# A change to a kernel

A Trainium2 kernel in raw Bass. Each change is traced through the code before it is run; then its result is given, and at the end why.

## The inputs

From the reference program:

~~~python
D_MODEL = 2048
BATCH = 1
SEQ = 256
DEPTH = 2
N_A_LAYERS = DEPTH // 2
N_B_LAYERS = DEPTH - N_A_LAYERS
SSM_WIDTH = D_MODEL // 2
SSM_GROUP = 16
SSM_GROUPS = SSM_WIDTH // SSM_GROUP
SSM_STATE = 64
DT_MIN = 0.001
DT_MAX = 0.1
N_HEADS = 16
HEAD_DIM = 128
N_KV_HEADS = 4
HEADS_PER_KV = N_HEADS // N_KV_HEADS
ATTN_WIDTH = N_HEADS * HEAD_DIM
KV_WIDTH = N_KV_HEADS * HEAD_DIM
N_BRANCH = 3
CMP_BLOCK = 32
CMP_STRIDE = 16
SEL_BLOCK = 64
N_SELECT = 16
WINDOW = 512
Q_BLOCK = 64
B_IN_WIDTH = ATTN_WIDTH * (1 + N_BRANCH) + N_BRANCH * N_HEADS
LN_EPS = 1e-5
DEEPNORM_ALPHA = (2 * DEPTH) ** 0.25
DEEPNORM_BETA = (8 * DEPTH) ** -0.25
MASK_VALUE = -1e30
FORCE_SCORE = 1e6
N_RET_HEADS = D_MODEL // (2 * HEAD_DIM)
N_NA_HEADS = D_MODEL // (2 * HEAD_DIM)
N_DIFF_HEADS = D_MODEL // (2 * HEAD_DIM)
N_X_HEADS = 4
X_HEAD_DIM = 128
N_MEM = 256
GRID_W = 64
NA_WIN_ROWS = 8
NA_WIN_COLS = 16
RET_CHUNK = 128
ATTN_BLOCK = 128
FFN_HIDDEN = -((-8 * D_MODEL) // (3 * 256)) * 256
def setup_inputs(seed=0):
    out = dict(first_inputs(seed))
    for name, value in second_inputs(seed + 1).items():
        if name != "x":
            out[name + "_2"] = value
    return out
def setup_inputs(seed=0):
    import zlib
    import numpy as np
    out = dict(_drawn_inputs(seed))
    spreads = {}
    factors = {'a_lam_re': 64.0,
     'a_lam_im': 48.056,
     'a_log_dt': 50.376,
     'a_b_re': 64.0,
     'a_b_im': 64.0,
     'a_c_re': 64.0,
     'a_c_im': 64.0,
     'a_b_glu': 8.0,
     'cmp_pos_k': 8.0,
     'cmp_pos_v': 8.0,
     'norm_xattn_g_2': 8.0,
     'norm_mem_g_2': 8.0,
     'norm_ffn_g_2': 2.766,
     'ret_out_g_2': 5.851,
     'na_q_g_2': 8.0,
     'na_k_g_2': 8.0,
     'na_rpb_2': 3.428,
     'diff_q_g_2': 7.781,
     'diff_k_g_2': 5.177,
     'lambda_k2_2': 3.317,
     'diff_out_g_2': 5.717,
     'xq_g_2': 8.0,
     'xk_g_2': 8.0}
    for name, (base, spread) in spreads.items():
        noise = np.random.default_rng([zlib.crc32(name.encode()), seed]).standard_normal(out[name].shape)
        drawn = base * np.exp(spread * noise) if base else spread * noise
        out[name] = jnp.asarray(drawn.astype(out[name].dtype))
    for name, factor in factors.items():
        out[name] = (out[name] * factor).astype(out[name].dtype)
    return out
~~~

## The kernel

This version passes the check below. Parts that the changes do not touch are left out, as marked.

~~~python
import math
from itertools import chain as join
from contextlib import ExitStack
import numpy as np
import concourse.bass as bass
from concourse import mybir
F32 = mybir.dt.float32
F32R = mybir.dt.float32r
ALU = mybir.AluOpType
ACT = mybir.ActivationFunctionType
AX_X = mybir.AxisListType.X
P = 128
D = 2048
T = 256
# ... lines 15 to 21 left out
SSM_TILES = 8
STATES = 64
GROUP = 16
NH = 16
DH = 128
# ... lines 27 to 36 left out
XH = 4
# ... lines 38 to 40 left out
DEPTH = 2
# ... lines 42 to 46 left out
ROUND = 1.5 * 2.0 ** 23
# ... lines 48 to 61 left out
        self.eng, self.sem, self.n = eng, sem, 0
    def add(self, ins):
        ins.then_inc(self.sem, 1)
        self.n += 1
    def settle(self):
        self.eng.wait_ge(self.sem, self.n)
class Dense:
    def __init__(self, plan, src, kt, cols, blocks, chunks, style, iters=1, hidden=False, joined=False):
        self.src, self.kt, self.cols, self.blocks, self.style = src, kt, cols, blocks, style
# ... lines 71 to 79 left out
    def pair(self, c):
# ... lines 81 to 93 left out
def program(nc, a, out):
    ctx = ExitStack()
    with ctx:
# ... lines 97 to 100 left out
        def sem(name):
            return ctx.enter_context(nc.semaphore(name))
# ... lines 103 to 126 left out
        mem_v = sb("mem_v", P, DEPTH, MT, XH * DH)
        score = sb("score", P, 2, 512)
        probT = sb("probT", P, 2, 512)
        ident = sb("ident", P, P)
# ... lines 131 to 133 left out
        earlier = sb("earlier", P, MT, T)
        later = causal
        time_row = earlier[:, 0, :]
        ssm = causal[:, :, :].rearrange("p m t -> p (m t)").rearrange("p (k j) -> p k j", j=32)
        cmp_mask = sb("cmp_mask", P, MT, NCMP)
        row_ok = sb("row_ok", P, MT)
        state_half = sb("state_half", P, 2)
# ... lines 141 to 144 left out
        colsA = sb("colsA", P, P)
# ... lines 146 to 173 left out
        psA = ps("psA", P, 2, 512)
        psB = ps("psB", P, 512)
        psC = ps("psC", P, 512)
        turn_banks = [psA[:, 0, :], psA[:, 1, :], psB[:, :], psC[:, :]]
        def area(at, *shape):
            n = int(np.prod(shape))
            v = arena[:, at:at + n]
            if len(shape) == 2:
                return v.rearrange("p (a b) -> p a b", a=shape[0])
            if len(shape) == 3:
                return v.rearrange("p (a b c) -> p a b c", a=shape[0], b=shape[1])
            return v
        hs = area(10752, MT, D)
# ... lines 187 to 197 stand in the diff
        ln_out = area(4608, 4, 2, T)
        kcT = area(0, KVH + 1, T)
        vcT = area(1280, KVH + 1, T)
        ksT = area(2560, KVH, T)
        kwT = area(3584, KVH, T)
        v_slc = area(4608, MT, 512)
        v_win = area(5632, MT, 512)
        qT = area(6656, NH // 2, T)
        zT = area(8704, NH // 2, T)
        gate_w = area(8704, FT, NGATE)
        gate_T = area(8704, T)[0:NGATE, :]
        oT = area(10752, NH, T)
        rqT, rkT, rgT = (area(2048 * k, H8, T) for k in range(3))
        rv = area(6144, MT, H8 * DH)
        nqT, nkT, nv = area(12288, H8, T), rkT, rv
        table = area(8192, H8, 2 * T)
        dqT, dkT = area(0, NH, T), area(4096, NH, T)
        alibi = [area(12288 + 512 * k, MT, T) for k in range(2)]
        dv = area(8192, MT, D)
        xqT = area(0, XH, T)
        silu_g, hid_f, up_left = (ffn_tmp[:, k, :, :] for k in range(3))
        A_RE, A_IM, A_DT, A_D, A_BGLU = 0, 32, 64, 96, 104
# ... lines 220 to 253 left out
            sem("scores_ready"), sem("scores_biased"), sem("max_ready"), sem("exp_ready"))
        probs_ready, probs_turned, probT_ready, o_ready, o_used = (
            sem("probs_ready"), sem("probs_turned"), sem("probT_ready"), sem("o_ready"), sem("o_used"))
# ... lines 257 to 262 stand in the diff
        phase_ready, trig_ready, bu_ready, bu_read = (
            sem("s5_phase_ready"), sem("s5_trig_ready"), sem("s5_bu_ready"), sem("s5_bu_read"))
        h_ready, y_ready, y_summed, gelu_done, glu_mixed = (
# ... lines 266 to 380 left out
        for part in (*nsa[0], *nsa[1], na, xat[0], dif, xat[1]):
# ... lines 382 to 409 left out
        for part in (norm_mem, norm_ret, norm_na, norm_x[0], norm_c, norm_do, norm_x[1]):
# ... lines 411 to 448 left out
        def await_chunk(eng, ph, c):
            eng.wait_ge(drained[ph.pair(c)], (ph.chunk0 + c) // 2 + 1)
        def await_turn(eng, call):
            eng.wait_ge(turned_l, FT * (call + 1))
        def take_left(act, ph, i, c, dst):
            act.wait_ge(blocks_done, ph.blocks_before(i, c, ph.blocks))
            first = 2 * ph.pair(c)
            act.copy(dst, acc[:, first:first + 2, 0:T]).then_inc(left_out, 1)
# ... lines 457 to 462 left out
        def drain_chunk(eng, ph, i, c, fn):
# ... lines 464 to 468 left out
            fn(i, c, src).then_inc(drained[ph.pair(c)], 1)
# ... lines 470 to 572 left out
        def _(pool):
# ... lines 574 to 594 left out
            for h in range(2):
                chain.add(pool.memset(state_half[STATES * h:STATES * (h + 1), h:h + 1], 1.0))
            chain.settle()
            chain.add(pool.affine_select(out=group_quarter[:, :, :], in_=group_quarter[:, :, :],
                                         compare_op=ALU.is_ge, fill=0.0, base=0,
                                         pattern=[[-GROUP, 2], [-2 * GROUP, 4]], channel_multiplier=1))
            chain.settle()
            chain.add(pool.affine_select(out=group_quarter[:, :, :], in_=group_quarter[:, :, :],
                                         compare_op=ALU.is_ge, fill=0.0, base=GROUP - 1,
                                         pattern=[[GROUP, 2], [2 * GROUP, 4]], channel_multiplier=-1))
# ... lines 605 to 622 left out
            chain.add(pool.iota(time_row, [[1, T]], base=0, channel_multiplier=0,
# ... lines 624 to 627 left out
            for k, name in enumerate(("a_b_re", "a_b_im")):
                pool.dma_start(b_raw[:, k, :].rearrange("p (j c) -> p j c", c=GROUP),
                               a[name][0].rearrange("(j h) q c -> (h q) j c", h=2)).then_inc(b_landed, 16)
            for k, name in enumerate(("a_c_re", "a_c_im")):
                pool.dma_start(c_raw[:, k, :].rearrange("p (f q) -> p f q", q=STATES),
                               a[name][0].rearrange("(f g) c q -> (g c) f q", f=8)).then_inc(b_landed, 16)
            pool.dma_start(rpb_pad[:, GRID - WIN_C:GRID - WIN_C + RPB_C],
# ... lines 635 to 646 stand in the diff
            def phase(q):
                i, j = s5_pair(q)
                sin, cos = s5_sin[q % 2], s5_cos[q % 2]
# ... lines 650 to 664 stand in the diff
            pool.wait_ge(c_signed, 1)
            pool.wait_ge(bbar_ready, 1)
            widen(0)
# ... lines 668 to 675 left out
            def load_ln(l):
                for k, name in enumerate(("ln_g", "ln_b")):
# ... lines 678 to 719 left out
        def _(pe):
# ... lines 721 to 741 left out
            def turn_chunk(call, ph, i, c):
                j = i * ph.body + c
                pe.wait_ge(drained[ph.pair(c)], ph.pair_uses(i, c) + 1)
# ... lines 745 to 780 left out
            def one_block(ph, i, c, b, turn_call=None, splits=(), hidden_before=None, late=None, tiles=None):
                xH, xL = inputs_at.get(id(ph), (actH, actL))
                if b == 0 and ph.chunk0 + c >= 2:
                    pe.wait_ge(drained[ph.pair(c)], ph.pair_uses(i, c))
                pair = acc[:, 2 * ph.pair(c):2 * ph.pair(c) + 2, :]
# ... lines 786 to 841 left out
            def glu_half(c, k):
                ph = s5_glu
                if k == 0 and ph.chunk0 + c >= 2:
                    pe.wait_ge(drained[ph.pair(c)], ph.pair_uses(0, c))
# ... lines 846 to 970 left out
            def attend(part):
                for t in range(len(part) + 3):
                    if t < len(part):
# ... lines 974 to 979 left out
                        for m, at, K in spans(u):
                            ins = pe.matmul(psA[:, n % 2, at:at + K], u["q"][:, m * P:(m + 1) * P],
# ... lines 982 to 984 left out
                    if 0 <= t - 1 < len(part):
# ... lines 986 to 990 left out
                        for m, at, K in spans(u):
                            for kt in range(-(-K // P)):
                                w = min(P, K - kt * P)
                                to = kt * T + (0 if "causal" in u and kt == 1 else m * P)
                                ins = pe.transpose(psB[0:w, to:to + P],
                                                   score[:, n % 2, at + kt * P:at + kt * P + w], ident[:, :])
                        ins.then_inc(probs_turned, 1)
                    if 0 <= t - 2 < len(part):
# ... lines 999 to 1006 left out
                        for o in range(u["halves"]):
                            for kt in range(kts):
                                w = min(P, K - kt * P)
                                first = P if "causal" in u and kt == 1 else 0
                                ins = pe.matmul(psC[:, o * T + first:(o + 1) * T], u["v"](kt, o),
# ... lines 1012 to 1020 left out
            second = acc[:, 2 * s5_u.pair(1), :]
            pe.transpose(second[:, 0:P], rowsA[:, :], ident[:, :])
            pe.transpose(second[:, P:2 * P], rowsB[:, :], ident[:, :])
            pe.transpose(second[:, 2 * P:3 * P], rowsC[:, :], ident[:, :]).then_inc(cols_turned, 1)
            u_blocks = block_steps(s5_u, TURN_X)
            next(u_blocks)
            next(u_blocks)
            pe.wait_ge(cols_copied, 3)
# ... lines 1029 to 1065 stand in the diff
                    if q + 1 < HALVES:
                        s5_inputs(q + 1)
                    if q % 2 == 0 and q // 2 + 1 < SSM_TILES:
                        s5_turn(q // 2 + 1)
                    yield
            def mem_turn(l):
                if l == 1:
                    await_chunk(pe, kv_mem[0][1], 0)
                yield from turn_steps(TURN_MEM[l], hs, RMS_MEM)
            items = join(u_blocks, block_steps(s5_z), *(join(mem_turn(l), block_steps(kv_mem[l][0], TURN_MEM[l]),
# ... lines 1076 to 1081 stand in the diff
            s5_outputs(HALVES - 1)
            for c in range(0, s5_glu.body, 2):
                glu_half(c, 0)
# ... lines 1085 to 1091 left out
            for s, (ph, src) in enumerate(zip(cmp_w1, (kcT, vcT))):
# ... lines 1093 to 1095 left out
                for b in range(ph.blocks):
                    n = ph.block0 + b
                    pe.wait_ge(landed[n % SLOTS], 16 * (n // SLOTS + 1))
                    for j in range(16):
                        at = 16 * b + j
                        ins = pe.matmul(psA[:, s, 0:(KVH + 1) * NCMP], ring[:, n % SLOTS, j * P:(j + 1) * P],
# ... lines 1102 to 1109 left out
            pe.matmul(psC[:, 0:2], mean_of[:, :], lam[:, 0:2], start=True, stop=True).then_inc(lam_sum, 1)
            pe.wait_ge(gate_l, 1)
            for k in range(FT):
                pe.matmul(psB[0:NGATE, :].rearrange("p (h t) -> p h t", h=2), gateH[:, k, :], act2[:, k, :, :],
                          start=k == 0, stop=False)
                ins = pe.matmul(psB[0:NGATE, T:2 * T], gateL[:, k, :], actH[:, k, :], start=False, stop=k == FT - 1)
# ... lines 1116 to 1118 left out
            pe.matmul(psC[:, 0:KVH * NCMP], w2[:, 0, :], cmp_hid[:, 0, :], start=True, stop=True)\
# ... lines 1120 to 1122 left out
            for m in range(MT):
                ins = pe.transpose(psB[:, m * NGATE:(m + 1) * NGATE], gate_T[:, m * P:(m + 1) * P],
                                   ident[0:NGATE, 0:NGATE])
# ... lines 1126 to 1240 left out
        def _(act):
# ... lines 1242 to 1259 left out
            def norm_out(call, l):
                for n in range(8 * call, 8 * call + 8):
# ... lines 1262 to 1268 left out
                    if n % 2 == 0:
                        act.wait_ge(ln_filled, 2 * (8 * l + n - 8 * call) + 2)
                        act.copy(actH[:, k:k + 2, :], ln_out[:, n % 4, :, :]).then_inc(ln_high, 1)
# ... lines 1272 to 1281 left out
            def split_weights(slot, split_slot, number, landings, first, halves=(0, 1)):
                act.wait_ge(landed[slot], landings)
                for k in halves:
# ... lines 1285 to 1287 left out
                    act.copy(wH[:, split_slot, cols], ring[:, slot, cols]).then_inc(h_made, 1)
# ... lines 1289 to 1321 left out
            def row_factors(rms):
                act.wait_ge(row_spread, DEFERRED.index(rms) + 1)
                act.copy(row_factor, psA[:, 0, 0:T]).then_inc(row_kept, 1)
# ... lines 1325 to 1344 left out
            def cross_probT(u):
# ... lines 1346 to 1348 left out
                act.copy(probT[:, n % 2, :], psB[:, :]).then_inc(probT_ready, 1)
            def cross_high(l, u):
                act.wait_ge(o_ready, u["n"] + 1)
                act.activation(xoH[:, u["q_head"], :], psC[:, 0:T], ACT.Identity).then_inc(cross_highs, 1)
# ... lines 1353 to 1422 left out
            def attend(part):
                for t in range(len(part) + 3):
# ... lines 1425 to 1433 left out
                    if 0 <= t - 1 < len(part):
# ... lines 1435 to 1441 left out
                        act.copy(probT[0:w, n % 2, 0:size], psB[0:w, 0:size]).then_inc(probT_ready, 1)
# ... lines 1443 to 1452 left out
            def small_numbers():
                act.wait_ge(cols_turned, 1)
                second = acc[:, 2 * s5_u.pair(1), :]
                act.copy(colsA[:, :], second[:, 0:P]).then_inc(cols_copied, 1)
                act.wait_ge(cols_copied, 1)
                act.activation(ssm[:, 0, :], colsA[:, A_DT:A_DT + 32], ACT.Exp).then_inc(step_sizes, 1)
                act.copy(colsB[:, :], second[:, P:2 * P]).then_inc(cols_copied, 1)
                act.copy(colsC[:, :], second[:, 2 * P:3 * P]).then_inc(cols_copied, 1)
                yield
                act.wait_ge(s5_exp, 1)
                act.activation(ssm[:, 1, :], ssm[:, 1, :], ACT.Exp).then_inc(s5_exp, 1)
                act.wait_ge(s5_frac0, 1)
                act.activation(ssm[:, 4, :], ssm[:, 3, :], ACT.Sin, scale=TURN).then_inc(s5_trig0, 1)
                chain.add(act.activation(ssm[:, 5, :], ssm[:, 3, :], ACT.Abs))
                chain.settle()
                act.activation(ssm[:, 5, :], ssm[:, 5, :], ACT.Sin, scale=-TURN, bias=consts[:, 2:3])\
# ... lines 1469 to 1482 left out
                for k in range(2):
                    cols = slice(k * D // 2, (k + 1) * D // 2)
# ... lines 1485 to 1488 left out
            def u_steps():
                numbers = small_numbers()
                next(numbers)
                for _ in block_steps(s5_u, lambda i, c, src: act.activation(
                        uT[:, bass.ds(i * 4 + 2 * c, 2), :], src, ACT.Identity)):
# ... lines 1494 to 1498 left out
            def s5_trig(q):
                sin, cos = s5_sin[q % 2], s5_cos[q % 2]
                act.wait_ge(phase_ready, q + 1)
                act.activation(sin, cos, ACT.Sin, scale=TURN).then_inc(trig_ready, 1)
                chain.add(act.activation(cos, cos, ACT.Abs))
                chain.settle()
                act.activation(cos, cos, ACT.Sin, scale=-TURN, bias=consts[:, 2:3]).then_inc(trig_ready, 1)
# ... lines 1506 to 1511 stand in the diff
                act.activation(g, g, ACT.Gelu_apprx_tanh).then_inc(gelu_done, 1)
            def s5_steps():
# ... lines 1514 to 1519 stand in the diff
                    yield
                    if q + 1 < HALVES:
                        s5_trig(q + 1)
            def mem_v_out(dst):
                return lambda i, c, src: act.activation(dst[:, :, :], src, ACT.Identity)
            def mem_keep(ph, dst):
# ... lines 1526 to 1529 left out
            items = join(
                u_blocks, block_steps(s5_z, lambda i, c, src: act.activation(
                    zT5[:, bass.ds(i * 4 + 2 * c, 2), :], src, ACT.Silu)),
                *(join(turn_steps(TURN_MEM[l], G_MEM + 16 * l), mem_keep(kv_mem[l][0], mem_kT[:, l]),
                       mem_keep(kv_mem[l][1], mem_v[:, l])) for l in range(DEPTH)))
# ... lines 1535 to 1540 stand in the diff
            act.wait_ge(y_ready, HALVES - 1)
            split_piece(S_GELU, 0)
            s5_gelu(1)
            act.wait_ge(gelu_done, 2)
            split_piece(S_GELU, 1)
            drain_chunk(act, kv_mem[1][1], 0, 0, mem_v_out(mem_v[:, 1]))
            def glu_gate(i, c, src):
                for f in range(2):
                    ft = 2 * c + f
                    ins = act.activation(glT[:, ft, :], src[:, f, :], ACT.Sigmoid,
                                         bias=colsA[:, A_BGLU + ft:A_BGLU + ft + 1])
# ... lines 1552 to 1555 left out
            for c, _ in enumerate(block_steps(s5_glu, glu_gate)):
# ... lines 1557 to 1567 left out
            for s, ph in enumerate(cmp_w1):
                dense(kv_slc[s], ksT[:, 2 * s:2 * s + 2, :])
                act.copy(mark[:, s:s + 1], consts[:, 0:1]).then_inc(h_made, 2 * ph.blocks)
                n = ph.block0 + ph.blocks
                split_weights(n % SLOTS, n % SPLIT_SLOTS, n - ph.blocks, 16 * (n // SLOTS + 1), n)
            for s in range(2):
                act.wait_ge(cmp_bias_ready, s + 1)
                act.activation(cmp_hid[:, s, :], psA[:, s, 0:KVH * NCMP], ACT.Gelu_apprx_tanh,
# ... lines 1576 to 1578 left out
            act.copy(gateH[:, :, :], gate_w).then_inc(gate_h, 1)
            dense(kv[0])
            act.wait_ge(lam_sum, 1)
            act.activation(lam[:, 2:4], psC[:, 0:2], ACT.Exp, scale=float(P)).then_inc(lam_exp, 1)
# ... lines 1583 to 1587 left out
            act.copy(gate_T, psB[0:NGATE, 0:T]).then_inc(gate_left, 1)
# ... lines 1589 to 1650 left out
            def silu_gates(i):
                for c in range(2):
                    act.wait_ge(drained[ab_rg.pair(c)], ab_rg.pair_uses(i, c) + 1)
# ... lines 1654 to 1660 left out
            def tail_act(l, turns):
# ... lines 1662 to 1664 left out
                for part, (ffn_in, ffn_out) in enumerate(parts):
# ... lines 1666 to 1669 left out
                    def hidden_high(i):
                        act.wait_ge(drained[ffn_in.pair(1)], ffn_in.pair_uses(i, 1) + 1)
                        act.activation(hidH[:, 2 * i:2 * i + 2, :], hid_f, ACT.Identity).then_inc(hid_h, 1)
                    for i in range(ffn_in.iters):
# ... lines 1674 to 1684 left out
                        wait_past(act, drained[ffn_in.pair(1)], ffn_in.pair_uses(i, 1))
# ... lines 1686 to 1688 left out
                        act.wait_ge(drained[ffn_in.pair(0)], ffn_in.pair_uses(i, 0) + 1)
# ... lines 1690 to 1741 left out
        def _(dve):
# ... lines 1743 to 1785 left out
            def layer_norm(call, l, turn_call):
# ... lines 1787 to 1792 left out
                for n in range(8 * turn_call, 8 * turn_call + 8):
# ... lines 1794 to 1801 left out
                    dve.tensor_tensor(actL[:, k:k + 2, :], full, high.bitcast(F32), ALU.subtract).then_inc(turned_l, 2)
# ... lines 1803 to 1819 left out
            def turn_steps(call, gain=None):
                for n in range(8 * call, 8 * call + 8):
                    dve.wait_ge(turned_h, 2 * n + 2 - 16 * sum(call > at for at in TURN_LN))
                    for f in range(2):
# ... lines 1824 to 1826 left out
                        dve.scalar_tensor_tensor(out=actL[:, k, :], in0=bank, scalar=scale,
                                                 in1=actH[:, k, :].bitcast(F32), op0=ALU.mult,
                                                 op1=ALU.subtract).then_inc(turned_l, 1)
# ... lines 1830 to 1837 left out
            def split(which):
                src, n, high, low = SPLITS[which]
                for k in range(0, n, 4):
                    dve.wait_ge(act_h, split_steps(which) + k // 4 + 1)
                    dve.tensor_tensor(low[:, k:k + 4, :], src[:, k:k + 4, :], high[:, k:k + 4, :].bitcast(F32),
                                      ALU.subtract).then_inc(act_l, 1)
            def split_weights(slot, split_slot, number):
                for k in range(2):
                    cols = slice(k * HALF, (k + 1) * HALF)
                    dve.wait_ge(h_made, number * 2 + (k + 1))
                    dve.tensor_tensor(wL[:, split_slot, cols], ring[:, slot, cols],
                                      wH[:, split_slot, cols].bitcast(F32), ALU.subtract).then_inc(l_made, 1)
# ... lines 1850 to 1861 left out
            def cross_probs(u):
# ... lines 1863 to 1867 left out
                dve.tensor_tensor(s, s, f.unsqueeze(2).to_broadcast([P, MT, T]), ALU.mult).then_inc(probs_ready, 1)
# ... lines 1869 to 1873 left out
            def cross_attention(l, steps, last_stats):
# ... lines 1875 to 1891 left out
                by_row_factor(dst, add_right(dve, xq, 0, 1, dst, dst)).then_inc(drained[xq.pair(1)], 1)
# ... lines 1893 to 1906 left out
            def one_block(ph, i, c, b, fn, then=None, rms=None):
# ... lines 1908 to 1910 left out
                if b == ph.blocks - 1 and ph.joined:
# ... lines 1912 to 1917 left out
                    ins.then_inc(drained[ph.pair(c)], 1)
# ... lines 1919 to 2037 left out
            def residual(ph, factor_, statistics=True, turns=None, beside=None):
                def add(i, c, src):
                    x = xtok[:, :, bass.ts(i * ph.body + c, ph.cols)]
                    if ph.hidden:
                        for m in range(MT):
                            ins = dve.scalar_tensor_tensor(out=x[:, m, :], in0=src[:, m, :], scalar=rstd[:, m:m + 1],
                                                           in1=x[:, m, :], op0=ALU.mult, op1=ALU.add)
                        return ins
                    if factor_ == 1.0:
                        return dve.tensor_tensor(x, x, src, ALU.add)
                    return dve.scalar_tensor_tensor(out=x, in0=x, scalar=factor_, in1=src, op0=ALU.mult,
                                                    op1=ALU.add)
                def chunk_stats(i, c):
                    dve.wait_ge(drained[ph.pair(c)], ph.pair_uses(i, c) + 1)
# ... lines 2052 to 2101 left out
            dve.tensor_copy(rowsA[64:96, :].rearrange("j (h p) -> j h p", h=2),
                            ldt2[64:96, :].unsqueeze(2).to_broadcast([32, 2, STATES])).then_inc(s5_dt, 1)
# ... lines 2104 to 2109 left out
            def small(out_, x, y, op):
                chain.add(dve.tensor_tensor(ssm[:, out_, :], x, y, op))
                chain.settle()
            def scaled_by(out_, x, s1, s2, op0, op1):
                chain.add(dve.tensor_scalar(ssm[:, out_, :], x, s1, s2, op0, op1))
                chain.settle()
            def V(k):
                return ssm[:, k, :]
            def later_numbers():
# ... lines 2119 to 2121 left out
                for k_gain, q_gain, n in ((C_NAK, C_NAQ, 1), (C_DK, C_DQ, 1), (C_XK, C_XQ, 2)):
                    chain.add(dve.scalar_tensor_tensor(
                        out=colsA[:, k_gain:k_gain + n], in0=colsA[:, k_gain:k_gain + n], scalar=SCALE,
                        in1=colsA[:, q_gain:q_gain + n], op0=ALU.mult, op1=ALU.mult))
                chain.add(dve.tensor_tensor(lam[:, 0:1], colsA[:, C_LAM:C_LAM + 1], colsA[:, C_LAM + 1:C_LAM + 2],
# ... lines 2127 to 2129 left out
                dve.tensor_tensor(lam[:, 1:2], colsA[:, C_LAM + 2:C_LAM + 3], colsA[:, C_LAM + 3:C_LAM + 4],
                                  ALU.mult).then_inc(lam_prod, 1)
                dve.tensor_tensor(decay[:, 2, :], decay[:, 0, :], decay[:, 1, :], ALU.max).then_inc(lg_abs, 1)
            def last_numbers():
                dve.wait_ge(lam_exp, 1)
                chain.add(dve.tensor_tensor(lam[:, 4:5], lam[:, 3:4], lam[:, 2:3], ALU.subtract))
# ... lines 2136 to 2140 left out
                chain.add(dve.tensor_tensor(decay[:, 3, :], decay[:, 3, :], decay[:, 2, :], ALU.subtract))
            def small_numbers():
                re, im = colsA[:, A_RE:A_RE + 32], colsA[:, A_IM:A_IM + 32]
                dve.wait_ge(step_sizes, 1)
                dve.tensor_tensor(V(1), re, V(0), ALU.mult).then_inc(s5_exp, 1)
                small(2, im, V(0), ALU.mult)
                scaled_by(6, V(2), 1.0 / TWO_PI, ROUND, ALU.mult, ALU.add)
                scaled_by(6, V(6), ROUND, None, ALU.subtract, ALU.bypass)
                for c in (PI2_A, PI2_B, PI2_C):
                    chain.add(dve.scalar_tensor_tensor(out=V(2), in0=V(6), scalar=-c, in1=V(2), op0=ALU.mult,
                                                       op1=ALU.add))
# ... lines 2152 to 2163 stand in the diff
                chain.add(dve.reciprocal(V(9), V(9)))
                chain.settle()
                small(10, V(7), re, ALU.mult)
                small(11, V(8), im, ALU.mult)
                small(10, V(10), V(11), ALU.add)
                small(12, V(10), V(9), ALU.mult)
                small(10, V(8), re, ALU.mult)
                small(11, V(7), im, ALU.mult)
                small(10, V(10), V(11), ALU.subtract)
                small(13, V(10), V(9), ALU.mult)
# ... lines 2174 to 2182 left out
            def s5_bbar():
                def per_state(v):
                    return v.unsqueeze(2).to_broadcast([P, 32, GROUP])
                def wide(v):
                    return v.rearrange("p (j c) -> p j c", c=GROUP)
                dve.wait_ge(b_landed, 64)
                br, bi = wide(b_raw[:, 0, :]), wide(b_raw[:, 1, :])
                for k, (x, y, op) in enumerate(((br, bi, ALU.subtract), (bi, br, ALU.add))):
                    chain.add(dve.tensor_tensor(wide(bbar[:, k, :]), x, per_state(V(12)), ALU.mult))
                    chain.add(dve.tensor_tensor(wide(bbar_t), y, per_state(V(13)), ALU.mult))
# ... lines 2193 to 2198 stand in the diff
                next(numbers)
                for _ in block_steps(s5_u):
                    next(numbers, None)
                    yield
            u_blocks = u_steps()
            for _ in range(U_FIRST):
# ... lines 2205 to 2219 stand in the diff
                    dve.wait_ge(trig_ready, 2 * q + 2)
                    dve.tensor_tensor(gr, bur, cos, ALU.mult).then_inc(bu_read, 1)
                    dve.tensor_tensor(t1, bui, sin, ALU.mult).then_inc(bu_read, 1)
                    dve.tensor_tensor(gi, bui, cos, ALU.mult).then_inc(bu_read, 1)
                    dve.tensor_tensor(t2, bur, sin, ALU.mult).then_inc(bu_read, 1)
# ... lines 2225 to 2234 stand in the diff
                        s5_sum(q // 2 - 1)
                    chain.settle()
                    dve.scalar_tensor_tensor(out=t2, in0=gi, scalar=-1.0, in1=sin, op0=ALU.mult, op1=ALU.mult)\
                        .then_inc(h_ready, 1)
                    dve.tensor_tensor(t1, gi, cos, ALU.mult).then_inc(h_ready, 1)
# ... lines 2240 to 2242 left out
                    dve.tensor_tensor(gr, gr, cos, ALU.mult).then_inc(h_ready, 1)
# ... lines 2244 to 2250 left out
            s5_sum(SSM_TILES - 1)
            split_piece(S_GELU, 1)
            for c, _ in enumerate(block_steps(s5_glu)):
                x = glT[:, 2 * c:2 * c + 2, :]
                await_chunk(dve, s5_glu, c)
                chain.add(dve.tensor_tensor(x, x, gT[:, 2 * c:2 * c + 2, :], ALU.mult))
# ... lines 2257 to 2270 left out
            for s, x in enumerate((kcT, vcT)):
# ... lines 2272 to 2275 left out
            for s, ph in enumerate(cmp_w1):
# ... lines 2277 to 2288 left out
            dve.tensor_tensor(gateL[:, :, :], gate_w, gateH[:, :, :].bitcast(F32), ALU.subtract).then_inc(gate_l, 1)
            keep(kv[0], v_slc)
            dve.wait_ge(gate_left, 1)
            dve.tensor_tensor(gate_T, gate_T, psB[0:NGATE, T:2 * T], ALU.add).then_inc(gate_added, 1)
# ... lines 2293 to 2346 left out
            def retention():
                for t in range(H8 + 1):
# ... lines 2349 to 2357 left out
                    if t >= 1:
                        dve.wait_ge(ro_ready, t)
                        dve.tensor_copy(rqT[:, t - 1, :], psC[:, 0:T]).then_inc(ro_copied, 1)
# ... lines 2361 to 2391 left out
            def tail_dve(l, turns, last_stats):
# ... lines 2393 to 2397 left out
                for part, (ffn_in, ffn_out) in enumerate(parts):
# ... lines 2399 to 2402 left out
                    def up(i):
# ... lines 2404 to 2406 left out
                        dve.tensor_tensor(hid_f, hid_f, silu_g, ALU.mult).then_inc(drained[ffn_in.pair(1)], 1)
                    def hidden_low(i):
                        dve.wait_ge(drained[ffn_in.pair(1)], ffn_in.pair_uses(i, 1) + 1)
                        dve.wait_ge(hid_h, i + (pairs_done + 1))
                        dve.tensor_tensor(hidL[:, 2 * i:2 * i + 2, :], hid_f, hidH[:, 2 * i:2 * i + 2, :].bitcast(F32),
                                          ALU.subtract).then_inc(hid_l, 1)
                    for i in range(ffn_in.iters):
# ... lines 2414 to 2432 left out
                        by_row_factor(silu_g, ins).then_inc(drained[ffn_in.pair(0)], 1)
# ... lines 2434 to 2524 left out
~~~

## The check

Each version is built for the chip and then run in the instruction-level simulator with its race detector on. The run must end, and the outputs must be finite and agree with the reference within bounds. A version can fail by a data race, a semaphore race, a deadlock, NaN or inf, wrong values, a read of memory that it has not written, or a refusal by the build. The simulator fills memory that was never written with NaN and refuses most reads of bytes that still belong to an earlier tile.

## Change 1, to the kernel above

~~~diff
--- before.py
+++ after.py
@@ -187,11 +187,16 @@
         rowsA, rowsB, rowsC = area(8192, P), area(8320, P), area(8448, P)
         uT, zT5, glT = (area(2048 * k, 8, T) for k in range(3))
         gT = uT
-        s5_sin, s5_cos = ([area(4096 + 1024 * k + 512 * c, 2, T) for k in range(2)] for c in range(2))
-        s5_work = [[area(6144 + 2048 * k + 512 * c, 2, T) for c in range(4)] for k in range(2)]
+        PAIRS = T // 2
+        s5_sin, s5_cos = ([area(4096 + 512 * k + 256 * c, 2, PAIRS) for k in range(2)] for c in range(2))
+        s5_work = [[area(6144 + 1024 * k + 256 * c, 2, PAIRS) for c in range(4)] for k in range(2)]
+        feed = [area(5120 + 32 * k, 32) for k in range(2)]
+        by_re, by_im = area(5184, 2, P), area(5440, 2, P)
+        turned_pair = [area(8192 + 512 * k, 4, P) for k in range(2)]
+        bbar_pair = area(9216, 2, 512)
         b_raw, bbar_t = area(6144, 2, 512), area(7168, 512)
         turned_bc = [area(10240, 4, P), spare[:, :].rearrange("p (a b) -> p a b", a=4)]
-        wide_bc = mem_v[:, 1].rearrange("p m d -> p (m d)")[:, 0:512].rearrange("p (a b) -> p a b", a=4)
+        wide_bc = mem_v[:, 1].rearrange("p m d -> p (m d)")[:, 0:768].rearrange("p (a b) -> p a b", a=6)
         bbar = score
         c_raw = probT
         ln_rows = area(10752, 2, D)
@@ -257,6 +262,8 @@
         branch_summed = sem("branch_summed")
         cross_highs = sem("cross_attention_highs_made")
         lags_summed, alibi_ready = sem("lags_summed"), sem("alibi_ready")
+        feed_summed, pair_ready, s5_frac2 = sem("s5_feed_summed"), sem("s5_pair_ready"), sem("s5_frac2")
+        pair_copied = sem("s5_pair_copied")
         s5_dt, s5_exp, s5_frac0, s5_trig0 = sem("s5_dt"), sem("s5_theta"), sem("s5_frac0"), sem("s5_trig0")
         bbar_ready, c_signed = sem("s5_bbar_ready"), sem("s5_c_signed")
         z_written, z_turned, z_copied = sem("s5_z_written"), sem("s5_z_turned"), sem("s5_z_copied")
@@ -635,12 +642,13 @@
                            a["na_rpb_2"][0].rearrange("h r c -> (h r) c")).then_inc(pad_landed, 16)
             def widen(i):
                 if i >= 1:
-                    pool.wait_ge(z_turned, i)
+                    pool.wait_ge(feed_summed, i)
                 for h in range(2):
-                    rows_b = wide_bc[:, 0:2, :].rearrange("p s (j h c) -> p s j h c", h=2, c=GROUP)[:, :, :, h, :]
-                    pool.tensor_scalar(
-                        rows_b, bbar[:, :, 4 * GROUP * i:4 * GROUP * (i + 1)].rearrange("p s (j c) -> p s j c", c=GROUP),
-                        state_half[:, h:h + 1], None, ALU.mult).then_inc(z_written, 1)
+                    for at, src in ((0, bbar), (4, bbar_pair)):
+                        rows_b = wide_bc[:, at:at + 2, :].rearrange("p s (j h c) -> p s j h c", h=2, c=GROUP)[:, :, :, h, :]
+                        pool.tensor_scalar(
+                            rows_b, src[:, :, 4 * GROUP * i:4 * GROUP * (i + 1)].rearrange("p s (j c) -> p s j c", c=GROUP),
+                            state_half[:, h:h + 1], None, ALU.mult).then_inc(z_written, 1)
                     pool.tensor_scalar(
                         wide_bc[:, 2:4, STATES * h:STATES * (h + 1)], c_raw[:, :, STATES * i:STATES * (i + 1)],
                         group_half[:, h:h + 1], None, ALU.mult).then_inc(z_written, 1)
@@ -650,15 +658,15 @@
                 if q >= 2:
                     pool.wait_ge(h_ready, 4 * (q - 1))
                 for k in range(2):
-                    chain.add(pool.tensor_scalar(cos[:, k, :], time_row, ssm[:, 3, 4 * i + j + k:4 * i + j + k + 1],
-                                                 None, ALU.mult))
+                    chain.add(pool.tensor_scalar(cos[:, k, :], time_row[:, 0:PAIRS],
+                                                 ssm[:, 15, 4 * i + j + k:4 * i + j + k + 1], None, ALU.mult))
                 chain.settle()
                 chain.add(pool.tensor_scalar(sin, cos, ROUND, None, ALU.add))
                 chain.settle()
                 chain.add(pool.tensor_scalar(sin, sin, ROUND, None, ALU.subtract))
                 chain.settle()
                 pool.tensor_tensor(cos, cos, sin, ALU.subtract).then_inc(phase_ready, 1)
-            pool.wait_ge(s5_frac0, 1)
+            pool.wait_ge(s5_frac2, 1)
             phase(0)
             pool.wait_ge(b_landed, 64)
             pool.tensor_scalar(c_raw[:, 1, :], c_raw[:, 1, :], -1.0, None, ALU.mult).then_inc(c_signed, 1)
@@ -1029,37 +1037,61 @@
             for _ in range(U_FIRST - 2):
                 next(u_blocks)
             def s5_turn(i):
-                pe.wait_ge(z_written, 4 * (i + 1))
+                pe.wait_ge(z_written, 6 * (i + 1))
                 if i >= 1:
-                    pe.wait_ge(z_copied, i)
+                    pe.wait_ge(pair_copied, 2 * i)
                 for z in range(4):
                     ins = pe.transpose(psB[:, z * P:(z + 1) * P], wide_bc[:, z, :], ident[:, :])
                 ins.then_inc(z_turned, 1)
+            def s5_turn_pair(i):
+                pe.wait_ge(z_copied, i + 1)
+                for z in range(2):
+                    pe.transpose(psB[:, z * P:(z + 1) * P], wide_bc[:, 4 + z, :], ident[:, :])
+                for j in range(4):
+                    rows_ = slice(32 * j, 32 * (j + 1))
+                    for s in range(2):
+                        ins = pe.matmul(psB[rows_, T:T + 32], wide_bc[:, s, rows_], turned_bc[i % 2][:, 2 + s, rows_],
+                                        start=s == 0, stop=s == 1)
+                ins.then_inc(feed_summed, 1)
             def s5_inputs(q):
                 i, j = s5_pair(q)
                 await_chunk(pe, s5_u, i // 2)
-                pe.wait_ge(z_copied, i + 1)
+                pe.wait_ge(pair_copied, 2 * (i + 1))
                 if q >= 1:
                     pe.wait_ge(bu_read, 4 * q)
                 for s in range(2):
-                    for k in range(2):
-                        rows_ = slice(32 * (j + k), 32 * (j + k + 1))
-                        ins = pe.matmul(psA[:, k, s * T:(s + 1) * T], turned_bc[i % 2][rows_, s, :],
-                                        uT[rows_, i, :], start=True, stop=True)
+                    for even in range(2):
+                        b_turned = (turned_bc[i % 2], turned_pair[i % 2])[even]
+                        for k in range(2):
+                            rows_ = slice(32 * (j + k), 32 * (j + k + 1))
+                            ins = pe.matmul(psA[:, k, s * PAIRS:(s + 1) * PAIRS], b_turned[rows_, s, :],
+                                            uT[rows_, i, 1 - even:T:2], start=even == 0, stop=even == 1)
                 ins.then_inc(bu_ready, 1)
             def s5_outputs(q):
                 i, j = s5_pair(q)
                 pe.wait_ge(h_ready, 4 * (q + 1))
                 if i >= 2:
                     pe.wait_ge(y_summed, i - 1)
+                pe.wait_ge(pair_ready, 2 * (i + 1))
+                even, odd = (psC[:, (i % 2) * T + PAIRS * e:(i % 2) * T + PAIRS * (e + 1)] for e in range(2))
                 for part in range(4):
                     for k in range(2):
                         rows_ = slice(32 * (j + k), 32 * (j + k + 1))
-                        ins = pe.matmul(psC[rows_, (i % 2) * T:(i % 2 + 1) * T], turned_bc[i % 2][:, 2 + part // 2, rows_],
-                                        s5_work[q % 2][part][:, k, :], start=part == 0, stop=part == 3)
+                        pe.matmul(odd[rows_, :], turned_bc[i % 2][:, 2 + part // 2, rows_],
+                                  s5_work[q % 2][part][:, k, :], start=part == 0, stop=part == 3)
+                for k in range(2):
+                    rows_ = slice(32 * (j + k), 32 * (j + k + 1))
+                    pe.matmul(even[rows_, :], feed[i % 2][rows_, :], uT[rows_, i, 0:T:2], start=True, stop=False)
+                for part in range(4):
+                    for k in range(2):
+                        rows_ = slice(32 * (j + k), 32 * (j + k + 1))
+                        ins = pe.matmul(even[rows_, 1:PAIRS], turned_pair[i % 2][:, 2 + part // 2, rows_],
+                                        s5_work[q % 2][part][:, k, 0:PAIRS - 1], start=False, stop=part == 3)
                 ins.then_inc(y_ready, 1)
             def s5_steps():
                 for q in range(HALVES):
+                    if q % 2 == 1 and (q + 1) // 2 < SSM_TILES:
+                        s5_turn_pair((q + 1) // 2)
                     yield
                     if q >= 1:
                         s5_outputs(q - 1)
@@ -1076,6 +1108,7 @@
                                                    block_steps(kv_mem[l][1])) for l in range(DEPTH)))
             s5_turn(0)
             next(items)
+            s5_turn_pair(0)
             s5_inputs(0)
             alternate(s5_steps(), items, S5_FILL)
             next(items)
@@ -1506,6 +1539,11 @@
             def s5_turned(i):
                 act.wait_ge(z_turned, i + 1)
                 act.copy(turned_bc[i % 2], psB[:, :].rearrange("p (a b) -> p a b", a=4)).then_inc(z_copied, 1)
+            def s5_turned_pair(i):
+                act.wait_ge(feed_summed, i + 1)
+                act.copy(turned_pair[i % 2][:, 0:2, :], psB[:, 0:T].rearrange("p (a b) -> p a b", a=2))\
+                    .then_inc(pair_copied, 1)
+                act.copy(feed[i % 2], psB[:, T:T + 32]).then_inc(pair_copied, 1)
             def s5_gelu(k):
                 act.wait_ge(y_summed, SSM_TILES // 2 * (k + 1))
                 g = gT[:, 4 * k:4 * k + 4, :]
@@ -1514,6 +1552,8 @@
                 for q in range(HALVES):
                     if q + 1 == HALVES:
                         s5_gelu(0)
+                    if q % 2 == 1 and (q + 1) // 2 < SSM_TILES:
+                        s5_turned_pair((q + 1) // 2)
                     yield
                     if q % 2 == 0 and q // 2 + 1 < SSM_TILES:
                         s5_turned(q // 2 + 1)
@@ -1535,6 +1575,7 @@
             s5_trig(0)
             s5_turned(0)
             next(items)
+            s5_turned_pair(0)
             alternate(s5_steps(), items, S5_FILL)
             next(items)
             act.wait_ge(gelu_done, 1)
@@ -2152,12 +2193,18 @@
                     chain.settle()
                 scaled_by(3, V(2), 1.0 / TWO_PI, 0.5, ALU.mult, ALU.min)
                 dve.tensor_scalar(V(3), V(3), -0.5, None, ALU.max).then_inc(s5_frac0, 1)
+                dve.wait_ge(s5_frac0, 1)
+                scaled_by(6, V(3), 2.0, ROUND, ALU.mult, ALU.add)
+                scaled_by(6, V(6), ROUND, None, ALU.subtract, ALU.bypass)
+                dve.scalar_tensor_tensor(out=V(15), in0=V(3), scalar=2.0, in1=V(6), op0=ALU.mult,
+                                         op1=ALU.subtract).then_inc(s5_frac2, 1)
                 yield
                 dve.wait_ge(s5_trig0, 2)
                 dve.wait_ge(s5_exp, 2)
-                small(7, V(1), V(5), ALU.mult)
+                small(14, V(1), V(1), ALU.mult)
+                small(0, V(1), V(5), ALU.mult)
                 small(8, V(1), V(4), ALU.mult)
-                scaled_by(7, V(7), -1.0, None, ALU.add, ALU.bypass)
+                scaled_by(7, V(0), -1.0, None, ALU.add, ALU.bypass)
                 small(9, re, re, ALU.mult)
                 small(10, im, im, ALU.mult)
                 small(9, V(9), V(10), ALU.add)
@@ -2193,6 +2240,12 @@
                     chain.settle()
                     chain.add(dve.tensor_tensor(bbar[:, k, :], bbar[:, k, :], bbar_t, op))
                     chain.settle()
+                for k, op in enumerate((ALU.subtract, ALU.add)):
+                    chain.add(dve.tensor_tensor(wide(bbar_pair[:, k, :]), wide(bbar[:, k, :]), per_state(V(0)), ALU.mult))
+                    chain.add(dve.tensor_tensor(wide(bbar_t), wide(bbar[:, 1 - k, :]), per_state(V(8)), ALU.mult))
+                    chain.settle()
+                    chain.add(dve.tensor_tensor(bbar_pair[:, k, :], bbar_pair[:, k, :], bbar_t, op))
+                    chain.settle()
                 dve.engine_nop().then_inc(bbar_ready, 1)
             def u_steps():
                 numbers = small_numbers()
@@ -2205,15 +2258,29 @@
                 next(u_blocks)
             def s5_sum(i):
                 dve.wait_ge(y_ready, 2 * i + 2)
-                dve.scalar_tensor_tensor(out=gT[:, i, :], in0=uT[:, i, :], scalar=colsA[:, A_D + i:A_D + i + 1],
-                                         in1=psC[:, (i % 2) * T:(i % 2 + 1) * T], op0=ALU.mult, op1=ALU.add)\
-                    .then_inc(y_summed, 1)
+                dve.scalar_tensor_tensor(out=gT[:, i, :].rearrange("p (k e) -> p e k", e=2),
+                                         in0=uT[:, i, :].rearrange("p (k e) -> p e k", e=2),
+                                         scalar=colsA[:, A_D + i:A_D + i + 1],
+                                         in1=psC[:, (i % 2) * T:(i % 2 + 1) * T].rearrange("p (e k) -> p e k", e=2),
+                                         op0=ALU.mult, op1=ALU.add).then_inc(y_summed, 1)
+            def s5_pairs(i):
+                def of_states(v):
+                    return v[:, 4 * i:4 * i + 4].unsqueeze(1).unsqueeze(3).to_broadcast([P, 2, 4, 32])
+                def of_tiles(v):
+                    return v.rearrange("p s (j c) -> p s j c", j=4)
+                dve.wait_ge(z_copied, i + 1)
+                c_turned, pair = turned_bc[i % 2][:, 2:4, :], turned_pair[i % 2]
+                chain.add(dve.tensor_tensor(of_tiles(by_re), of_tiles(c_turned), of_states(V(0)), ALU.mult))
+                chain.add(dve.tensor_tensor(of_tiles(by_im), of_tiles(c_turned), of_states(V(8)), ALU.mult))
+                chain.settle()
+                dve.tensor_tensor(pair[:, 2, :], by_re[:, 0, :], by_im[:, 1, :], ALU.add).then_inc(pair_ready, 1)
+                dve.tensor_tensor(pair[:, 3, :], by_re[:, 1, :], by_im[:, 0, :], ALU.subtract).then_inc(pair_ready, 1)
             def s5_steps():
                 for q in range(HALVES):
                     i, j0 = s5_pair(q)
                     sin, cos = s5_sin[q % 2], s5_cos[q % 2]
                     gr, t2, gi, t1 = s5_work[q % 2]
-                    bur, bui = psA[:, :, 0:T], psA[:, :, T:2 * T]
+                    bur, bui = psA[:, :, 0:PAIRS], psA[:, :, PAIRS:T]
                     if q >= 2:
                         dve.wait_ge(y_ready, q - 1)
                     dve.wait_ge(bu_ready, q + 1)
@@ -2225,10 +2292,12 @@
                     dve.wait_ge(bu_read, 4 * q + 4)
                     chain.add(dve.tensor_tensor(gr, gr, t1, ALU.add))
                     chain.add(dve.tensor_tensor(gi, gi, t2, ALU.subtract))
+                    if q % 2 == 0:
+                        s5_pairs(i)
                     yield
                     chain.settle()
                     for k in range(2):
-                        mag = ssm[:, 1, 4 * i + j0 + k:4 * i + j0 + k + 1].to_broadcast([P, T])
+                        mag = ssm[:, 14, 4 * i + j0 + k:4 * i + j0 + k + 1].to_broadcast([P, PAIRS])
                         for g in (gr, gi):
                             chain.add(dve.tensor_tensor_scan(g[:, k, :], mag, g[:, k, :], 0.0, ALU.mult, ALU.add))
                     if q >= 2 and q % 2 == 0:
~~~

### Trace

1. Hunks in order.
- Arena: sin/cos at 4096..5120, `feed` 5120..5184, `by_re` 5184..5440, `by_im` 5440..5696, `s5_work` 6144..8192, `turned_pair` 8192..9216, `bbar_pair` 9216..10240; `wide_bc` grows to 6×128.
- New semaphores `feed_summed`, `pair_ready`, `s5_frac2`, `pair_copied`.
- Pool `widen`: waits `feed_summed`, six `z_written` per tile. `phase`: 128 columns, `ssm[:,15]`, waits `s5_frac2`.
- PE: `s5_turn` waits change; new `s5_turn_pair` into psB; `s5_inputs` accumulates two matmuls; `s5_outputs` writes even and odd halves of psC.
- ACT: `s5_turned_pair` copies psB to `turned_pair` and `feed`.
- DVE: V(15), V(14), V(0); `bbar_pair`; strided `s5_sum`; `s5_pairs`; scan over PAIRS.

2. Space. Do the areas collide? They are disjoint and end at `turned_bc[0]` (10240). `mem_v[:,1]` holds MT×XH×DH; with MT=2 that is 1024, above 768. `turned_pair[0]` covers rowsA..C (8192..8576), read by PE transposes before `cols_copied`. `b_raw`/`bbar_t` (6144..7680) lie under `s5_work` and are finished at `bbar_ready`, which precedes `widen(0)` and so `bu_ready`. `ssm` has 512/32 = 16 rows, so 15 is the last legal one.

3. V(0). ACT reads nothing from it after writing; DVE's reads of the step size end before `s5_exp` reaches 2. The overwrite with Re λ̄ follows `dve.wait_ge(s5_exp, 2)`. V(15) is guarded by `s5_frac2`; `dve.wait_ge(s5_frac0, 1)` covers the read of V(3).

4. psB chain. `s5_turn(0)`: `z_written` ≥ 6, then `z_turned` 1. ACT copy gives `z_copied` 1. `s5_turn_pair(0)` waits for it and gives `feed_summed` 1. ACT copies give `pair_copied` 2. `s5_turn(1)` waits `pair_copied` ≥ 2 and `z_written` ≥ 12; `widen(1)` waits `feed_summed` ≥ 1, after the last PE read of `wide_bc`. Tile 7: 48, 14, then `s5_turn_pair(7)` at q=13 waits `z_copied` 8. Every bank hand-over has a wait. `pair_copied` is waited only at even values.

5. Deadlock? PE step q=1 begins with `s5_turn_pair(1)`, needing `z_copied` 2, which ACT gives after the yield of q=0 from `s5_turn(1)` at PE's end of q=0. ACT q=1 then waits `feed_summed` 2. PE q=1 after the yield: `s5_outputs(0)` needs `pair_ready` 2 from DVE q=0, `s5_inputs(2)` needs `pair_copied` 4. No cycle in printed lines; `alternate` and the calls of `widen` are left out.

6. Reuse of double buffers. Is `turned_pair[i%2][:,0:2]` or `feed[i%2]` overwritten while tile i−2 is read? For i=2, ACT waits `feed_summed` 3, raised at PE step 3; the last reader of `feed[0]` is `s5_outputs(1)` at step 2. The Trainium skill, TensorE page, states that matmuls complete in program order, which orders these. `s5_pairs(2)` at DVE q=4 follows `y_ready` ≥ 3, covering outputs 0 and 1. `by_re` is rewritten in `s5_pairs(i+1)`; several semaphore waits on later DVE instructions lie between.

7. PSUM flags, `s5_turn_pair`. For each j, s=0 starts and s=1 adds in quadrant j, columns 256..288. Groups in different quadrants are independent; the start clears bits, not the transposed data in columns 0..256. Clean.

8. PSUM flags, `s5_inputs`. Banks k=0,1 are separate. Per bank: s=0 start, add; s=1 start, add. No two groups are open together. Row tiles j+k go to different banks; the `even` pair uses the same row tile.

9. PSUM flags, `s5_outputs`. The odd group closes per quadrant first. The feed matmul starts on `even`, setting bits on 128 columns; the four parts add on columns 1..127. Accumulation is right. Row tiles: the feed matmul for j+k=1 has K=32 at partitions 32..64 and output partitions 32..64, so k=0 and k=1 write different quadrants. It follows and precedes K=128 matmuls into the same bank and quadrant. The Trainium skill, PSUM page, reports collisions for different row tiles of one tiling mode; here the modes differ and the full-height matmul shares the row group. A possible conflict, not shown certain. The added feed matmuls sit between `wait` lines and `y_ready` on the last matmul.

10. Mathematics of the recurrence. g_k = h_{2k+1} = λ̄² g_{k−1} + B̄u_{2k+1} + λ̄B̄u_{2k}. `even`=0 reads `1:T:2` with B̄, `even`=1 reads `0:T:2` with `bbar_pair`. `bbar_pair` re = br·V0 − bi·V8, im = bi·V0 + br·V8. Magnitude V(14) = |λ̄|², phase frac(2·V3)·k. y_{2k} = Cλ̄ g_{k−1} + Re(CB̄)u_{2k}; the shift `1:PAIRS` against `0:PAIRS-1` matches. The psC halves are (e k) with e=0 even, and t = 2k+e in `s5_sum`.

11. `s5_pairs`. `c_turned` holds Cr and −Ci. pair2 = Cr·a + (−Ci)·b = Re(Cλ̄). pair3 = −Ci·a − Cr·b = −Im(Cλ̄). Layout: partitions (h,q), columns (j,32), scaled by column 4i+j. Consistent with `per_state`.

12. `feed`. Is it block-diagonal by group? out[m,n] = Σ_p `wide_bc[p,s,m]`·`turned_bc[p,2+s,n]`. B wide: p=(h,q), m=(j,h',c), nonzero for h=h'. C wide: row (g,c), column 64h+q, times `group_half[:,h]`; after transposing, p=(h,q), n=(g,c), nonzero where the group's parity is h, going by the name; its definition is left out. Within block j, m and n meet only in the same group. Sum Br·Cr − Bi·Ci = Re(CB̄), as lhsT [input channel, output channel]. The copy places block j at partitions 32j, where `feed[rows_, :]` reads it. All four quadrants are written.

13. DVE same-engine hazards. In `s5_bbar` the first new write of `bbar_t` follows `chain.settle()`. In `s5_sum`, out equals in0 under the same pattern, and the feed matmuls reading `uT[:, i]` finish before `y_ready` 2i+2. sin/cos no longer share `glT` differently; `glT` 4096..6144 now also covers `feed`/`by_*`, written after the glu matmuls that follow `s5_outputs(15)` on PE.

14. Range. The scaled `a_log_dt` makes dt tiny; squaring |λ̄| ≤ 1 or underflowing to 0 gives finite values, given negative `a_lam_re`, whose draw is left out. V(15) lies in [−0.5, 0.5].

15. Legality. Stride-2 moving operands, a 127-column fp32 output and output partition 96 with K=32 at row 96: tile position matches both start partitions. `of_states` has three free dimensions; both inputs start at partition 0.

16. Weighing. No certain fault appears. The riskiest new access is the feed matmul into psC beside full-height matmuls, then ACT's rewrite of `feed[i % 2]`, closed by `act.wait_ge(feed_summed, i + 1)` and matmul order. The forecast is a pass, with a bank conflict the next most likely outcome.

Verdict before the run: it passes the check (chance of passing: 70 in 100).

### Result

The version passed the check. It also gave the right result on a Trainium2 chip.

## Why change 1 passed

A near version failed with a data race:

~~~text
PsumBankConflict: PSUM bank conflict (core 0): PE WRITE(psA) and the earlier DVE READ(psA) both use PSUM bank 5, partitions 0-31, and nothing orders them: the earlier instruction is DVE instruction #81 and engine PE is only synchronized with DVE instructions through #76.
Prior Instruction I-28436 : DVE TensorCopy out=[dt.float32@arena_set+5120:[[14848, 128], [1, 32]]] in=[dt.float32@psA_set+768:[[1024, 128], [1, 32]]]  update:S[s5_pair_ready]++1
[cut]
~~~

From that version to this one (the hunks that bear on the fault; 6 others are left out):

~~~diff
--- before.py
+++ after.py
@@ -264,4 +264,5 @@
         lags_summed, alibi_ready = sem("lags_summed"), sem("alibi_ready")
         feed_summed, pair_ready, s5_frac2 = sem("s5_feed_summed"), sem("s5_pair_ready"), sem("s5_frac2")
+        pair_copied = sem("s5_pair_copied")
         s5_dt, s5_exp, s5_frac0, s5_trig0 = sem("s5_dt"), sem("s5_theta"), sem("s5_frac0"), sem("s5_trig0")
         bbar_ready, c_signed = sem("s5_bbar_ready"), sem("s5_c_signed")
@@ -1039,15 +1040,16 @@
                 pe.wait_ge(z_written, 6 * (i + 1))
                 if i >= 1:
-                    pe.wait_ge(z_copied, 2 * i)
+                    pe.wait_ge(pair_copied, 2 * i)
                 for z in range(4):
-                    pe.transpose(psB[:, z * P:(z + 1) * P], wide_bc[:, z, :], ident[:, :])
+                    ins = pe.transpose(psB[:, z * P:(z + 1) * P], wide_bc[:, z, :], ident[:, :])
+                ins.then_inc(z_turned, 1)
+            def s5_turn_pair(i):
+                pe.wait_ge(z_copied, i + 1)
                 for z in range(2):
-                    ins = pe.transpose(psA[:, 0, T + z * P:T + (z + 1) * P], wide_bc[:, 4 + z, :], ident[:, :])
-                ins.then_inc(z_turned, 1)
-            def s5_feed(i):
+                    pe.transpose(psB[:, z * P:(z + 1) * P], wide_bc[:, 4 + z, :], ident[:, :])
                 for j in range(4):
                     rows_ = slice(32 * j, 32 * (j + 1))
                     for s in range(2):
-                        ins = pe.matmul(psA[rows_, 1, T:T + 32], wide_bc[:, s, rows_], turned_bc[i % 2][:, 2 + s, rows_],
+                        ins = pe.matmul(psB[rows_, T:T + 32], wide_bc[:, s, rows_], turned_bc[i % 2][:, 2 + s, rows_],
                                         start=s == 0, stop=s == 1)
                 ins.then_inc(feed_summed, 1)
@@ -1055,7 +1057,5 @@
                 i, j = s5_pair(q)
                 await_chunk(pe, s5_u, i // 2)
-                pe.wait_ge(z_copied, 2 * (i + 1))
-                if j == 0:
-                    s5_feed(i)
+                pe.wait_ge(pair_copied, 2 * (i + 1))
                 if q >= 1:
                     pe.wait_ge(bu_read, 4 * q)
@@ -1537,6 +1540,9 @@
                 act.wait_ge(z_turned, i + 1)
                 act.copy(turned_bc[i % 2], psB[:, :].rearrange("p (a b) -> p a b", a=4)).then_inc(z_copied, 1)
-                act.copy(turned_pair[i % 2][:, 0:2, :], psA[:, 0, T:2 * T].rearrange("p (a b) -> p a b", a=2))\
-                    .then_inc(z_copied, 1)
+            def s5_turned_pair(i):
+                act.wait_ge(feed_summed, i + 1)
+                act.copy(turned_pair[i % 2][:, 0:2, :], psB[:, 0:T].rearrange("p (a b) -> p a b", a=2))\
+                    .then_inc(pair_copied, 1)
+                act.copy(feed[i % 2], psB[:, T:T + 32]).then_inc(pair_copied, 1)
             def s5_gelu(k):
                 act.wait_ge(y_summed, SSM_TILES // 2 * (k + 1))
@@ -2260,10 +2269,8 @@
                 def of_tiles(v):
                     return v.rearrange("p s (j c) -> p s j c", j=4)
-                dve.wait_ge(z_copied, 2 * (i + 1))
-                dve.wait_ge(feed_summed, i + 1)
+                dve.wait_ge(z_copied, i + 1)
                 c_turned, pair = turned_bc[i % 2][:, 2:4, :], turned_pair[i % 2]
                 chain.add(dve.tensor_tensor(of_tiles(by_re), of_tiles(c_turned), of_states(V(0)), ALU.mult))
                 chain.add(dve.tensor_tensor(of_tiles(by_im), of_tiles(c_turned), of_states(V(8)), ALU.mult))
-                dve.tensor_copy(feed[i % 2], psA[:, 1, T:T + 32]).then_inc(pair_ready, 1)
                 chain.settle()
                 dve.tensor_tensor(pair[:, 2, :], by_re[:, 0, :], by_im[:, 1, :], ALU.add).then_inc(pair_ready, 1)
~~~

The fragile place is the PSUM hand-over of the new `feed` and pair results. The Trainium skill, PSUM page, states that two engines on one bank and quadrant collide even at disjoint columns, so waits must guard the bank.

Here these results go through psB, one engine at a time. `s5_turn_pair` opens with `pe.wait_ge(z_copied, i + 1)`. ACT copies after `act.wait_ge(feed_summed, i + 1)`. The next `s5_turn` waits on `pe.wait_ge(pair_copied, 2 * i)`. In the printed lines of the S5 steps DVE reads psA only in the four `bu_read` products, which `pe.wait_ge(bu_read, 4 * q)` covers.

The near version summed `feed` into `psA[rows_, 1, T:T + 32]` and read it with `dve.tensor_copy(feed[i % 2], psA[:, 1, T:T + 32])`. That copy is I-28436: `psA_set+768` is 512 + 256, and `arena_set+5120` is `feed[0]`. It is the fifth DVE instruction after the last `bu_read`, following two combines and two products, which matches #76 and #81.

The PE instruction is cut from the message. It is likely `s5_inputs(1)` writing `psA[:, 1, ...]` in columns 0 to 255, ordered against DVE only by `bu_read` at 4, since PE first waits on `pair_ready` in `s5_outputs(0)`, a step later.

The trace in hindsight. Step 4 decided it, by finding a wait at every psB hand-over.

Step 3 is false in "DVE's reads of the step size end before `s5_exp` reaches 2": `small(2, im, V(0), ALU.mult)` is not ordered by that count; its own `chain.settle()` closes it.

The result speaks against the conflict of step 9 without proving it absent: no bank conflict was reported for the feed matmuls, and the chip run was right.

Steps 2, 5, 12, 13 and 14 rested on left-out lines or guesses (MT, `alternate`, `group_half`, the glu order, the draws). Steps 10 to 12 are likely barely tested: if log dt was drawn within ln 0.001 to ln 0.1, the factor 50.376 puts dt below 1e-50, zero in fp32, so B̄ vanishes (not run).

To carry over. When a change parks a new result in the free columns of a PSUM bank that PE keeps writing, check that PE's next write to that bank waits on a count that cannot be met before the new read is complete, not on a count that earlier reads already meet.
